# A change to a kernel

A Trainium2 kernel in raw Bass. Each change is traced through the code before it is run; then its result is given, and at the end why.

## The inputs

From the reference program:

~~~python
D_MODEL = 1024
BATCH = 1
SEQ = 128
DEPTH = 2
DEC_BATCH = 1
DEC_SEQ = 256
PAST_LEN = 128
GRID_W = 64
D_CONV = 512
CONV_K = 31
N_HEADS = 8
QK_NOPE = 64
QK_ROPE = 32
QK_DIM = QK_NOPE + QK_ROPE
V_DIM = 64
Q_LORA = 256
KV_LORA = 128
N_GROUPS = 4
EXPERTS_PER_GROUP = 4
N_EXPERTS = N_GROUPS * EXPERTS_PER_GROUP
TOP_K_IN_GROUP = 2
D_EXPERT = 256
ROPE_BASE = 10000.0
Q_BLOCK = 128
EPS = 1e-6
IN_W = 2 * D_CONV + Q_LORA + KV_LORA + QK_ROPE + 2 * D_MODEL
kernel_name = 'hybrid_conv_mla_hmoe_diffusion_step'
~~~

The reference program's inputs, by name, type and shape:

~~~text
x_prompt: float32 [1, 128, 1024]
x_sample: float32 [1, 256, 1024]
cache_ckv: float32 [1, 2, 128, 128]
cache_krope: float32 [1, 2, 128, 32]
c: float32 [1, 1024]
c_ctx: float32 [1024]
w_ada: float32 [2, 1024, 6144]
b_ada: float32 [2, 6144]
norm1: float32 [2, 1024]
w_in: float32 [2, 1024, 3488]
q_lora_norm: float32 [2, 256]
w_uq: float32 [2, 256, 768]
kv_lora_norm: float32 [2, 128]
w_ukv: float32 [2, 128, 1024]
q_norm: float32 [2, 96]
k_norm: float32 [2, 96]
w_o: float32 [2, 512, 1024]
conv_dw: float32 [2, 31, 512]
conv_dw_b: float32 [2, 512]
conv_ln_g: float32 [2, 512]
conv_ln_b: float32 [2, 512]
w_pw2: float32 [2, 512, 1024]
w_out: float32 [2, 1024, 1024]
norm2: float32 [2, 1024]
w_group: float32 [2, 1024, 4]
b_group: float32 [2, 4]
w_expert: float32 [2, 1024, 16]
b_expert: float32 [2, 16]
w1: float32 [2, 16, 1024, 256]
w3: float32 [2, 16, 1024, 256]
w2: float32 [2, 16, 256, 1024]
~~~

## The kernel

This version passes the check below. Parts that the changes do not touch are left out, as marked.

~~~python
from contextlib import ExitStack
import numpy as np
import concourse.bass as bass
from concourse import mybir
F32 = mybir.dt.float32
I32 = mybir.dt.int32
F32R = mybir.dt.float32r
ALU = mybir.AluOpType
ACT = mybir.ActivationFunctionType
AX_X = mybir.AxisListType.X
P = 128
LAYERS = 2
D = 1024
KD = D // P
CTX, LAT, PAST = 128, 256, 128
TOK = CTX + LAT
# ... lines 17 to 20 left out
DC = 512
KC = DC // P
# ... lines 23 to 30 left out
GROUPS, EPG = 4, 4
# ... lines 32 to 37 left out
Z_W = U_W - 2 * HALF
Z_LAT = CTX + HALF
UNIT = 2048
SLOTS = 6
ADA_UNITS = 6 * D * KD // UNIT
ADA_FIRST = 2 * D * KD // UNIT
# ... lines 44 to 53 stand in the diff
    if l == 0:
        out = []
        for b in range(FIRST_STEPS):
            out += [("first", b), ("first", FIRST_STEPS + b)]
            if b < 2:
                out.append(("lat", b))
        out.append(("glu", 0))
        for c in range(1, KC):
# ... lines 62 to 70 stand in the diff
    nxt = iter(range(ADA_FIRST))
    for name in ("wo", "pw2"):
        for c in range(2):
            out += [(name, c), ("next", next(nxt))]
    for c in range(4):
        out.append(("wout", c))
        out += [("next", next(nxt)) for _ in range(NEXT_WOUT[c])]
    assert not list(nxt)
    return out
PRE = [[e for e in pre_stream(l) if l < LAYERS - 1 or e[0] != "next"] for l in range(LAYERS)]
PRE_AT = [{e: n for n, e in enumerate(units)} for units in PRE]
PRE_UNITS = [len(units) for units in PRE]
PRE_BASE = [sum(PRE_UNITS[:l]) for l in range(LAYERS + 1)]
PAIR = 2
PAIRS = GROUPS // PAIR
PAIR_EXPERTS = PAIR * EPG
PAIR_UNITS = 3 * PAIR_EXPERTS
SPLIT = [e for e in PRE[0] if e[0] in ("lat", "glu", "gate", "wo", "pw2", "wout")]
# ... lines 89 to 91 left out
MOE_PLACES = 4
# ... lines 93 to 113 left out
C_ID, C_ONE, C_TRI, C_SLOT, C_FOLD, C_ROPE, C_ORD, C_ADA = 0, 128, 256, 384, 512, 544, 544 + 64, 544 + 68
# ... lines 115 to 121 left out
BACK_BANKS = (2, 3, 6, 7, 0, 1, 4, 5)
# ... lines 123 to 139 left out
def adas_after(l, kind, c):
    n = PRE_AT[l][(kind, c)] + 1
    out = []
    while n < PRE_UNITS[l] and PRE[l][n][0] in ("ada", "next"):
        out.append(PRE[l][n])
        n += 1
    return out
# ... lines 147 to 174 left out
def pre_jobs():
    jobs = []
    def add(name, index, taker, bank=None):
        if bank is None:
            bank = add.next
            add.next = (add.next + 1) % add.banks
        jobs.append((name, index, bank, taker))
    add.next, add.banks = 0, ADA_BANK
    add("ss", 0, "act")
    for t in range(TT):
        add("lat", t, "dve", 4 + t)
    for c in range(KC):
        add("glu_a", c, "dve")
        add("glu_b", c, "act")
        if c == LATT_AFTER:
# ... lines 190 to 215 left out
    add.next, add.banks = 0, ADA_BANK
# ... lines 217 to 238 left out
    for _k, (_n, _i, _, _) in enumerate([j for j in JOBS if j[3] == _who]):
# ... lines 240 to 244 left out
def build(nc, wpre, wmoe, x0, cond, par_in, const_in, x_out, ckv_out, kr_out):
    ctx = ExitStack()
    with ctx:
# ... lines 248 to 253 left out
        def place(name, n, dt=F32, at=None):
            assert name not in names
            names.add(name)
            if at is None:
                at = region(n)
            return nc.alloc_sbuf_tensor_at(name, [P, n], dt, offset=at)[:, :]
# ... lines 260 to 278 left out
        rs = place("rs", Z_W, at=rs_at)
# ... lines 280 to 283 left out
        kr_at = region(KT * ROPE)
        kr = v3(place("kr", KT * ROPE, at=kr_at), KT)
# ... lines 286 to 293 stand in the diff
        h_lo = v3(place("h_lo", KD * TOK, F32R), KD)
        XW = TOK + 2
# ... lines 296 to 304 left out
        conv_at = region(KC * (U_W + Z_W) + 16)
        hrow_lo = v3(place("hrow_lo", TT * D, F32R, at=conv_at), TT)
        srow = v3(place("srow", 2 * P, F32R, at=conv_at + 4 * TT * D), 2)
        assert TT * D + 2 * P <= KC * (U_W + Z_W) + 16
        u = v3(place("u", KC * U_W, at=conv_at), KC)
        z = v3(place("z", KC * Z_W, at=up32(conv_at + 4 * KC * U_W)), KC)
        cT_hi = v3(place("cT_hi", KC * TOK, F32R, at=conv_at), KC)
# ... lines 312 to 379 left out
        low = sm(TT)
# ... lines 381 to 396 left out
        most = sm(4)
        assert at[0] <= SMALL
        rt_at = [0]
        def rt(n):
            rt_at[0] += n
            return route_rows[:, rt_at[0] - n:rt_at[0]]
        tmp16 = rt(TT * 16)
        rms = rt(TT)
        inv = rt(TT)
# ... lines 406 to 412 stand in the diff
        ones = const[:, C_ONE:C_ONE + P]
        tri = const[:, C_TRI:C_TRI + P]
# ... lines 415 to 422 left out
        dw = pf("dw").rearrange("p (c n) -> p c n", c=KC)
# ... lines 424 to 431 left out
        set_up = sem("set_up")
# ... lines 433 to 461 left out
        psum_full = sem("psum_full")
        taken = {"act": sem("psum_taken_by_act"), "dve": sem("psum_taken_by_dve")}
        sq_ready = sem("sq_ready")
        squares_added = sem("squares_added")
# ... lines 466 to 487 left out
        routed = sem("routed")
# ... lines 489 to 501 left out
        back_full = sem("back_full")
        x_moe = sem("x_moe")
# ... lines 504 to 508 left out
        def value_of(eng, e):
            return e if isinstance(e, int) else eng.snap(e)
        def moe_slot(l, m):
            return pre_slot(l, PRE_UNITS[l] + m)
        def landed16(eng, done):
            return value_of(eng, done * (16 * (PAIR_UNITS // SLOTS)))
        def turns_in(l, n):
# ... lines 516 to 526 stand in the diff
        def wait_full(eng, l, name, index=0):
            eng.wait_ge(psum_full, l * len(FULL_JOBS) + (FULL[(name, index)] + 1))
        def wait_taken(eng, l, name, index=0):
            who, n = TAKEN[(name, index)]
            eng.wait_ge(taken[who], l * N_TAKEN[who] + (n + 1))
        def wait_weighed(eng, l, n):
            p, t = divmod(n, TT)
            if t == TT - 1:
                wait_full(eng, l, "oT", p)
            else:
                eng.wait_ge(pv_done, l * (H // 2) * (TT - 1) + (p * (TT - 1) + t + 1))
        def ps_of(name, index=0):
            return ps[:, JOBS[JOB[(name, index)]][2], :]
        def splits_before(eng, l, done):
            return value_of(eng, l * PRE_SPLITS + done * PAIR_UNITS)
        def wait_made(eng, base, n):
            eng.wait_ge(split_lo, base + (n + 2))
        def make_hi(eng, l, base, use16, n):
            at = PRE_AT[l][SPLIT[n]]
            eng.wait_ge(w_landed[pre_slot(l, at)], use16 + turns_in(l, at))
            earlier = [m for m in range(EARLY_SPLITS if n >= EARLY_SPLITS else 0, n) if place_of(m) == place_of(n)]
            if earlier:
                eng.wait_ge(split_used, base + (earlier[-1] + 1))
            nc.scalar.activation(w_hi[place_of(n)], slot(pre_slot(l, at)), ACT.Copy).then_inc(split_hi, 1)
        def make_lo(eng, l, base, n):
            eng.wait_ge(split_hi, base + (n + 1))
# ... lines 553 to 557 left out
        @block.sync
        def _(sp):
            sp.dma_start(cond_sb[:, :, :], cond).then_inc(loaded, 16)
# ... lines 561 to 568 stand in the diff
                    e = PRE[l][n]
                    if e in SPLIT_AT:
                        sp.wait_ge(split_lo, base + (SPLIT_AT[e] + 2))
                    else:
                        sp.wait_ge(raw_used, raw_base + sum(e not in SPLIT_AT for e in PRE[l][:n + 1]))
                for n in range(PRE_UNITS[l]):
                    if n >= SLOTS:
                        wait_read(n - SLOTS)
                    elif l > 0:
                        sp.wait_ge(split_lo, base + (n - SLOTS + 2))
                    sp.dma_start(slot(pre_slot(l, n)), wpre[PRE_BASE[l] + n]).then_inc(w_landed[pre_slot(l, n)], 16)
                def experts(i, pair, layers_first=False):
                    split_base = splits_before(sp, l, i)
                    for m in range(PAIR_UNITS):
# ... lines 583 to 585 left out
                        else:
                            sp.wait_ge(split_lo, split_base + (PRE_SPLITS + m - SLOTS + 2))
                        sp.dma_start(slot(at), wmoe[l, pair, m]).then_inc(w_landed[at], 16)
                experts(done, 0, layers_first=True)
                for pair in range(1, PAIRS):
                    experts(done + pair, pair)
                sp.wait_ge(routed, l + 1)
                n = passes(sp, l)
                with sp.If(n > 1):
                    with sp.Fori(1, n) as p:
                        with sp.Fori(0, PAIRS) as pair:
# ... lines 597 to 605 stand in the diff
        @block.gpsimd
        def _(pool):
            pool.dma_start(par, par_in[0]).then_inc(par_loaded, 16)
            for l in range(LAYERS):
                pool.wait_ge(squares_added, l + 1)
                settle(pool)
# ... lines 612 to 625 left out
                if l < LAYERS - 1:
                    pool.wait_ge(routed, l + 1)
                    pool.dma_start(par, par_in[l + 1]).then_inc(par_loaded, 16)
        @block.tensor
        def _(pe):
            mm = nc.tensor.matmul
            held = []
            def first(ins):
                if held:
                    ins.then_inc(held.pop(0), 1)
                return ins
# ... lines 637 to 649 left out
            def split_product(out, lhs, rhs, start=True, stop=True, await_chunk=None):
                n = len(lhs)
                for i, ((lh, ll), (rh, rl)) in enumerate(zip(lhs, rhs)):
                    if await_chunk is not None:
                        await_chunk(i)
                    for j, (a, b) in enumerate(((lh, rh), (lh, rl), (ll, rh))):
                        m = mm(out, a, b, start=(start and i == 0 and j == 0), stop=(stop and i == n - 1 and j == 2))
                        if i == 0 and j == 0:
                            first(m)
                return m
            def ada_rows_of(w, u, units):
                w = v3(w, KD)
                at = COND_AT - 2 * u
                for c in range(2):
                    for j in range(4):
                        m = mm(ps[32 * j:32 * j + 32, ADA_BANK, 0:ADA_COLS], condp[:, 2 * j + c, at:at + 32], w[:, 2 * j + c, :],
                               start=(u == 0 and c == 0), stop=(u == units - 1 and c == 1))
                        if c == 0 and j == 0:
                            first(m)
                return m
            def ada_columns(batches):
                pe.wait_ge(ada_taken, batches)
                for c in range(2):
                    m = mm(ps[:, ADA_BANK, c * 32:(c + 1) * 32], ada_rows[:, c * P:(c + 1) * P], fold, start=True, stop=True)
                    if c == 0:
                        first(m)
# ... lines 676 to 683 stand in the diff
                    j = JOB[(name, index)]
                    bank = JOBS[j][2]
                    earlier = [(n, i) for n, i, b, _ in JOBS[:j] if b == bank][-1:] + ([source] if source else [])
# ... lines 687 to 694 left out
                def split_unit(kind, c, chunks, width=None):
# ... lines 696 to 698 left out
                    hi, lo = (v3(a[place_of(n)][:, 0:used], chunks) for a in (w_hi, w_lo))
                    return lambda a, b: [(hi[:, d, a:b], lo[:, d, a:b]) for d in range(chunks)]
                def pairs(hi, lo, chunks, a, b):
                    return [(hi[:, d, a:b], lo[:, d, a:b]) for d in range(chunks)]
                def first_rows(b, k):
                    if k == 0:
                        pe.wait_ge(adaT_taken, b)
                    m = ada_rows_of(raw_unit("first", k * FIRST_STEPS + b), k, 2)
# ... lines 707 to 709 left out
                def ada(entry):
                    kind, n = entry
                    first_unit, end = ADA_PARTS[kind]
                    w = raw_unit(kind, n)
                    if n == first_unit:
                        pe.wait_ge(adaT_taken, batches_before(l, kind))
                        if kind == "next":
                            wait_taken(pe, l, "pT", max(i for i in range(SCORES) if TURN_BANKS[i % 3] == ADA_BANK))
                        else:
                            pe.wait_ge(x_moe, done * KD + (BACK_BANKS.index(ADA_BANK) + 1))
                    m = ada_rows_of(w, n - first_unit, end - first_unit)
                    if n == end - 1:
                        m.then_inc(ada_full, 1)
# ... lines 723 to 730 stand in the diff
                    for t in range(TT):
                        m = split_product(outs[t][:, 0:LAT_W], pairs(h_hi, h_lo, KD, t * P, (t + 1) * P)[c:c + 1],
                                          w[c % 4:c % 4 + 1], start=(c == 0), stop=(c == KD - 1))
                        if c == KD - 1:
                            m.then_inc(psum_full, 1)
                    if c % 4 == 3:
                        held.append(split_used)
                if l == 0:
                    first_rows(0, 0)
                    square_sum()
                    first_rows(0, 1)
                    ada_columns(1)
                    outs = [begin("lat", t) for t in range(TT)]
# ... lines 744 to 746 left out
                        ada_columns(b + 1)
                        latent(2 * b - 2, outs)
                        latent(2 * b - 1, outs)
# ... lines 750 to 759 stand in the diff
                        if c == LAT_ADA:
                            for e in adas_after(l, "lat", 1):
                                ada(e)
                tokens = pairs(h_hi, h_lo, KD, 0, TOK)
                for c in range(KC):
                    w = split_unit("glu", c, KD)
                    for half, name in enumerate(("glu_a", "glu_b")):
                        out = begin(name, c)
                        split_product(out[:, 0:TOK], w(half * P, (half + 1) * P), tokens).then_inc(psum_full, 1)
                    held.append(split_used)
                    for e in adas_after(l, "glu", c):
                        ada(e)
                    if c == LATT_AFTER:
                        for n in range(3):
                            out = begin("latT", n, source=("lat", TT - 1))
                            transposes(out, [cq[:, t, n * P:(n + 1) * P] if n < 2 else ckv[:, t, :] for t in range(TT)]
                                       ).then_inc(psum_full, 1)
# ... lines 777 to 779 left out
                for tap in range(TAPS):
                    for j in range(QUADS):
# ... lines 782 to 784 left out
                        if tap == TAPS - 1:
                            m.then_inc(psum_full, 1)
                w = raw_unit("uq", 0)
                for j in range(2 * TT):
# ... lines 789 to 791 left out
                    product(out[:, 0:n], [cqT[:, c, t * P:(t + 1) * P] for c in range(2)],
                            [w[:, c * H * QK + half * n:c * H * QK + (half + 1) * n] for c in range(2)]
                            ).then_inc(psum_full, 1)
                held.append(raw_used)
                w = raw_unit("ukv", 0)
                for t in range(KT):
                    for half, name in enumerate(("k", "v")):
                        out = begin(name, t, source=("latT", 2))
                        product(out[:, 0:512], [ckvT[:, t * P:(t + 1) * P]], [w[:, half * 512:(half + 1) * 512]]
                                ).then_inc(psum_full, 1)
# ... lines 802 to 806 left out
                m.then_inc(psum_full, 1)
                for c in range(KD):
                    w = split_unit("gate", c, KD)
                    for half in range(2):
                        out = begin("gate", 2 * c + half)
                        split_product(out[:, 0:TOK], w(half * P, (half + 1) * P), tokens).then_inc(psum_full, 1)
# ... lines 813 to 818 left out
                product(out[:, 0:Z_W], [ones] * KC, [z[:, c, :] for c in range(KC)]).then_inc(psum_full, 1)
                for n, (name, tiles) in enumerate((("qT", TT), ("kT", KT))):
                    pe.wait_ge(qk_ready, l * 2 + (n + 1))
                    for hd in range(H):
                        out = begin(name, hd)
                        transposes(out[0:QK, :], [q[:, t, hd, :] if n == 0 else k[:, t, hd, :] for t in range(tiles)]
                                   ).then_inc(psum_full, 1)
                    if n == 0:
                        out = begin("var")
                        pe.wait_ge(z_squared, l + 1)
                        product(out[:, 0:Z_W], [ones] * KC, [u[:, c, HALF:HALF + Z_W] for c in range(KC)]
                                ).then_inc(psum_full, 1)
                        ada_columns(batches_before(l, "ada") + 1)
                def scores(i):
# ... lines 833 to 836 left out
                    product(out[:, 0:n], [qT[0:QK, hd, t * P:(t + 1) * P]], [keys]).then_inc(psum_full, 1)
                def turn_probs(i):
                    hd, t = score_of(i)
                    out = begin("pT", i)
                    if TURN_BANKS[i % 3] == ADA_BANK and i < 3:
                        pe.wait_ge(adaT_taken, batches_before(l, "ada") + 1)
# ... lines 843 to 845 left out
                    m.then_inc(psum_full, 1)
                def weigh(n):
# ... lines 848 to 857 left out
                    m.then_inc(psum_full if t == TT - 1 else pv_done, 1)
                def wo_ahead(c):
                    n = SPLIT_AT[("wo", 0)]
                    hi, lo = (v3(a[place_of(n)], 4) for a in (w_hi, w_lo))
# ... lines 862 to 870 left out
                hi, lo = (v3(a[place_of(n)], 4)[:, 3, :] for a in (w_hi, w_lo))
                wait_taken(pe, l, "oT", 3)
                for c in range(4):
                    a, b = c * P, (c + 1) * P
                    split_product(ps_of("wo", c)[:, 0:TOK], [(hi[:, a:b], lo[:, a:b])], pairs(oT_hi, oT_lo, 4, 0, TOK)[3:],
                                  start=False).then_inc(psum_full, 1)
# ... lines 877 to 879 left out
                def widen(name, n, rhs, await_first=None):
                    w = split_unit(name, n, len(rhs))
                    for c in range(4):
# ... lines 883 to 885 left out
                        split_product(out[:, 0:TOK], w(c * P, (c + 1) * P), rhs).then_inc(psum_full, 1)
# ... lines 887 to 892 left out
                transposes(out, [shift_flat[:, b * P:(b + 1) * P].bitcast(F32) for b in range(2)]).then_inc(psum_full, 1)
# ... lines 894 to 896 left out
                def turn_rows(c):
                    out = begin("hrow", c)
                    pe.wait_ge(xa_ready, l * KD + (c + 1))
                    transposes(out, [xa[:, c, t * P:(t + 1) * P] for t in range(TT)]).then_inc(psum_full, 1)
# ... lines 901 to 920 left out
                for c in range(KD):
# ... lines 922 to 925 left out
                    split_product(out[:, 0:TOK], w(half * P, (half + 1) * P), tokens,
                                  await_chunk=(lambda i: pe.wait_ge(merged, l * KD + (i + 1))) if c == 0 else None
                                  ).then_inc(psum_full, 1)
# ... lines 929 to 933 left out
                logit_tile(6, 0, True).then_inc(psum_full, 1)
# ... lines 935 to 938 left out
                pe.wait_ge(sq_ready, l * 2 * KD + 2 * KD)
                for t in range(TT):
                    m = mm(out[:, t:t + 1], h[:, KD - 1, t * P:(t + 1) * P], ones[:, 0:1], start=False, stop=(t == TT - 1))
                m.then_inc(psum_full, 1)
# ... lines 943 to 954 left out
                m.then_inc(psum_full, 1)
# ... lines 956 to 964 left out
                m.then_inc(psum_full, 1)
                assert not held
                pe.wait_ge(routed, l + 1)
# ... lines 968 to 970 left out
                if l < LAYERS - 1:
                    pe.wait_ge(adaT_taken, batches_before(l, "next") + 1)
# ... lines 973 to 1003 left out
                def pair_round(i, leads, last):
# ... lines 1005 to 1007 left out
                    def up(e, half):
# ... lines 1009 to 1013 left out
                        if half == 0:
                            if e < 2:
                                pe.wait_ge(x_moe, i * KD + (BACK_BANKS.index(2 + e) + 1))
                            else:
                                pe.wait_ge(hm_ready, ex0 + (e - 1))
                        hi, lo = v3(w_hi[m % MOE_PLACES], 4), v3(w_lo[m % MOE_PLACES], 4)
# ... lines 1020 to 1026 left out
                    def turn(e):
                        pe.wait_ge(hm_ready, ex0 + (e + 1))
                        if e == 0:
                            pe.wait_ge(x_moe, i * KD + KD)
# ... lines 1031 to 1034 left out
                    def down(e):
# ... lines 1036 to 1040 left out
                        hi, lo = v3(w_hi[m % MOE_PLACES], 2), v3(w_lo[m % MOE_PLACES], 2)
# ... lines 1042 to 1059 left out
                    if leads:
                        pe.wait_ge(cw_ready, pe.snap(i + PAIRS))
# ... lines 1062 to 1087 left out
                    for c in range(BACK_EARLY, KD):
                        bank = BACK_BANKS[c]
# ... lines 1090 to 1099 left out
                with pe.Fori(0, n) as p:
                    i0 = pe.snap(done + p * PAIRS)
                    pe.wait_ge(x_moe, i0 * KD + KD)
                    place_sums(i0)
                    for quarter in range(QUARTERS):
# ... lines 1105 to 1110 stand in the diff
            count = [0]
            def chain(ins):
                count[0] += 1
                ins.then_inc(act_order, 1)
                act.wait_ge(act_order, count[0])
            def rewind():
                if count[0]:
                    act.sem_clear(act_order)
                    count[0] = 0
# ... lines 1120 to 1138 stand in the diff
                    hi(1 if l > 0 else 0)
                    for c in range(KD):
                        if l > 0 and c == 0 or l == 0 and c % 2 == 0:
# ... lines 1142 to 1146 left out
                        if l == 0 and c == 3:
                            hi(1)
                norm()
                hi(2)
                for t in range(TT):
                    wait_full(act, l, "lat", t)
                    src = ps_of("lat", t)
# ... lines 1154 to 1156 left out
                chain(af(unused[:, TT * LAT_W:TT * LAT_W + ROPE], pf("cache_kr"), ACT.Square, accum_out=kr_ss[:, TT:TT + 1]))
# ... lines 1158 to 1172 left out
                for j in range(2 * TT):
# ... lines 1174 to 1177 left out
                    elif n_sq == 0:
                        wait_taken(act, l, "glu_a", KC - 1)
# ... lines 1180 to 1210 left out
                af(rs[:, :], ps_of("var")[:, 0:Z_W], ACT.Sqrt, bias=eps[:, 0:1], scale=1.0 / DC).then_inc(taken["act"], 1)
# ... lines 1212 to 1266 left out
                for c in range(KD):
# ... lines 1268 to 1272 left out
                    af(h[:, c, :], x[:, c, :], ACT.Square).then_inc(sq_ready, 1)
# ... lines 1274 to 1277 left out
                wait_full(act, l, "ss", 1)
                af(rms, ps_of("ss", 1)[:, 0:TT], ACT.Sqrt, bias=eps[:, 0:1], scale=1.0 / D).then_inc(taken["act"], 1)
                for c in range(HROW_EARLY, KD):
                    rows_top(c)
                act.wait_ge(routed, l + 1)
# ... lines 1283 to 1292 left out
                def make_hi_of(i):
                    mbase = act.snap(splits_before(act, l, i) + PRE_SPLITS)
                    m16 = act.snap(landed16(act, i))
                    def hi(m):
                        act.wait_ge(w_landed[moe_slot(l, m)], m16 + turns_in(l, PRE_UNITS[l] + m))
                        act.wait_ge(split_used, mbase + (m - MOE_PLACES + 1))
                        af(w_hi[m % MOE_PLACES], slot(moe_slot(l, m)), ACT.Copy).then_inc(split_hi, 1)
                    return hi
                def pair_round(i, last):
                    hi = make_hi_of(i)
# ... lines 1303 to 1320 left out
                    def total(n):
# ... lines 1322 to 1324 left out
                    for kind, n in pair_steps(last):
# ... lines 1326 to 1329 left out
                        elif kind != "weights":
                            {"split": hi, "places": places, "gate": silu, "turn": hT, "sum": total}[kind](n)
                with act.Fori(0, n) as p:
                    i0 = act.snap(done + p * PAIRS)
                    hi = make_hi_of(i0)
                    hi(0)
# ... lines 1336 to 1338 left out
                    hi(1)
                    gathered(i0, 2)
                    gathered(i0, 3)
                    act.wait_ge(ex_in, act.snap(i0 + PAIRS))
                    af(exo, ex, ACT.Exp).then_inc(ex_out, PAIRS)
# ... lines 1344 to 1349 stand in the diff
            vs = nc.vector.tensor_scalar
            stt = nc.vector.scalar_tensor_tensor
            copy = nc.vector.tensor_copy
            count = [0]
            def mark(ins):
                count[0] += 1
                ins.then_inc(dve_order, 1)
                return count[0]
            def chain(ins):
                mark(ins)
                dve.wait_ge(dve_order, count[0])
            def rewind():
                dve.wait_ge(dve_order, count[0])
                dve.sem_clear(dve_order)
                count[0] = 0
# ... lines 1365 to 1371 stand in the diff
            mark(vs(oh_r[:, TT, :], const[:, 0:GROUPS], 0.0, None, ALU.mult))
            rewind()
            def ada_copy(batches):
                dve.wait_ge(ada_full, batches)
                copy(ada_rows, ps[:, ADA_BANK, 0:ADA_COLS]).then_inc(ada_taken, 1)
            def ada_finish(batches, out, bias, units):
                dve.wait_ge(adaT_full, batches)
                src = ps[:, ADA_BANK, 0:64].rearrange("p (c u s) -> p c u s", c=2, s=2)[:, :, 0:units, :]
                vt(out.rearrange("p (u c) s -> p c u s", c=2), src,
                   bias.rearrange("p (u c) -> p c u", c=2).unsqueeze(3).broadcast_to([P, 2, units, 2]), ALU.add
                   ).then_inc(adaT_taken, 1)
            def first_finish(b):
                dve.wait_ge(adaT_full, b + 1)
                src = ps[:, ADA_BANK, 0:64].rearrange("p (c u s) -> p c u s", c=2, s=2)[:, :, 0:2, :]
                out = mod[:, 0:2 * ADA_FIRST, :].rearrange("p (k b c) s -> p b c k s", k=2, c=2)[:, b]
                bias = const[:, C_ADA:C_ADA + 2 * ADA_FIRST].rearrange("p (k b c) -> p b c k", k=2, c=2)[:, b]
# ... lines 1388 to 1407 stand in the diff
                               pf(name)[:, a:b].unsqueeze(2).broadcast_to([P, b - a, 2]), ALU.add, ALU.mult)
                def first_gain(b):
# ... lines 1410 to 1416 left out
                else:
                    dve.wait_ge(adaT_taken, batches_before(l, "ada"))
# ... lines 1419 to 1421 left out
                def norm(below):
                    wait_taken(dve, l, "ss", 0)
                    chain(nc.vector.reciprocal(rs[:, 0:TOK], rs[:, 0:TOK]))
# ... lines 1425 to 1456 left out
                for t in range(TT):
# ... lines 1458 to 1460 left out
                    copy(kr[:, t, :], src[:, QL + KVL:QL + KVL + ROPE]).then_inc(taken["dve"], 1)
# ... lines 1462 to 1534 left out
                vt(hs4, hs4, kr_ss.unsqueeze(2).broadcast_to([P, KT, H]), ALU.add).then_inc(head_summed, 1)
# ... lines 1536 to 1580 left out
                dve.wait_ge(adaT_taken, batches_before(l, "ada") + 1)
# ... lines 1582 to 1587 left out
                def copy_pT(i):
# ... lines 1589 to 1592 left out
                    copy(probsT[:, i % TURNED, 0:n], ps_of("pT", i)[:, 0:n]).then_inc(taken["dve"], 1)
# ... lines 1594 to 1622 left out
                for c in range(KC):
                    dve.wait_ge(cT_hi_done, l * KC + (c + 1))
# ... lines 1625 to 1643 left out
                for c in range(KD):
                    wait_full(dve, l, "pw2", c)
                    vt(gates[:, c, :], gates[:, c, :], ps_of("pw2", c)[:, 0:TOK], ALU.mult).then_inc(taken["dve"], 1)
                    wait_taken(dve, l, "pw2", c)
                    vt(gates[:, c, :], gates[:, c, :], gates[:, KD + c, :], ALU.add).then_inc(sum_raw, 1)
                    if c:
                        finish_sum(c - 1)
                    if c % 4 == 3:
                        if c == KD - 1:
                            finish_sum(c)
                        lo(next(splits))
# ... lines 1655 to 1659 left out
                mark(copy(xa[:, :, TOK:XW], shift2))
                for c in range(KD):
                    if l < LAYERS - 1 and c == KD - 2:
                        ada_copy(batches_before(l, "next") + 1)
                    if l < LAYERS - 1 and c == KD - 1:
                        ada_finish(batches_before(l, "next") + 1, mod[:, 0:2 * ADA_FIRST, :],
                                   pf("b_ada")[:, 2 * (ADA_UNITS - ADA_FIRST):2 * ADA_UNITS], ADA_FIRST)
# ... lines 1667 to 1673 stand in the diff
                                ALU.mult, ALU.add)
                    m.then_inc(taken["dve"], 1)
                    wait_taken(dve, l, "wout", c)
                    for st, (a, b) in enumerate(((0, CTX), (CTX, TOK))):
                        m = vs(xa[:, c, a:b], x[:, c, a:b], amp[:, 1, c, st:st + 1], None, ALU.mult)
                    m.then_inc(xa_ready, 1)
                    if c % 2:
# ... lines 1681 to 1687 stand in the diff
                mark(vs(rms_flat, const[:, 0:TT * P], 0.0, None, ALU.mult))
                dve.wait_ge(dve_order, count[0])
                top = rms_rows.rearrange("p t (j n) -> p t j n", j=QUADS)
                mark(copy(top[:, 0, :, 0:3:2], rms[:, 0:1].unsqueeze(2).broadcast_to([P, QUADS, 2])))
                for t in range(1, TT):
                    mark(copy(top[:, t, :, 3:6:2], rms[:, t:t + 1].unsqueeze(2).broadcast_to([P, QUADS, 2])))
                dve.wait_ge(dve_order, count[0])
                mark(lower(top[:, 0, :, 1], rms[:, 0:1].broadcast_to([P, QUADS]), top[:, 0, :, 0]))
                mark(lower(top[:, 1:TT, :, 4], rms[:, 1:TT].unsqueeze(2).broadcast_to([P, TT - 1, QUADS]), top[:, 1:TT, :, 3]))
                def b4(a):
                    return a.unsqueeze(2).broadcast_to([P, TT, 4])
                def one_hot(dst, src, m):
                    chain(vt(tie, src, b4(m), ALU.is_ge))
                    chain(stt(tie, tie, -8.0, order4.unsqueeze(1).broadcast_to([P, TT, 4]), ALU.mult, ALU.add))
                    chain(nc.vector.tensor_reduce(low, tie, AX_X, ALU.min))
                    return vt(dst, tie, b4(low), ALU.is_equal)
                wait_full(dve, l, "lg")
                src = ps_of("lg")[:, 0:(TT + 2) * NR].rearrange("p (t n) -> p t n", n=NR)
                chain(vt(lshift, src[:, TT:TT + 2, :], pf("route_b").unsqueeze(1).broadcast_to([P, 2, NR]), ALU.add))
                for t in range(TT):
                    m = stt(lg[:, t, :], src[:, t, :], inv[:, t:t + 1], lshift[:, min(t, 1), :], ALU.mult, ALU.add)
# ... lines 1709 to 1711 left out
                chain(nc.vector.tensor_reduce(best, g_lg, AX_X, ALU.max))
# ... lines 1713 to 1718 left out
                mark(vt(tie, rank[:, 0:TT, :], oh_g, ALU.mult))
                nc.vector.tensor_reduce(most[:, 0:1], rank[:, TT, :], AX_X, ALU.max).then_inc(taken["dve"], 1)
                dve.wait_ge(dve_order, count[0])
                mark(nc.vector.tensor_reduce(pos, tie, AX_X, ALU.add))
# ... lines 1723 to 1731 stand in the diff
                def make_pick(g):
                    for b in range(PAIR):
                        for t in range(TT):
# ... lines 1735 to 1737 left out
                def choose(i0):
                    mark(vt(ex[:, :, 0:4], g_lg, b4(best), ALU.subtract))
                    for t in range(TT):
                        own = tmp16[:, t * 16:(t + 1) * 16].rearrange("p (e g) -> p e g", e=EPG)
                        mark(vt(own, lg[:, t, GROUPS:NR].rearrange("p (g e) -> p e g", g=GROUPS),
                                oh_g[:, t, :].unsqueeze(1).broadcast_to([P, EPG, GROUPS]), ALU.mult))
                    dve.wait_ge(dve_order, count[0])
                    chain(nc.vector.tensor_reduce(e_own.rearrange("p t e -> p (t e)"),
                                                  tmp16.rearrange("p (n g) -> p n g", g=GROUPS), AX_X, ALU.add))
                    chain(nc.vector.tensor_reduce(m1, e_own, AX_X, ALU.max))
                    chain(one_hot(oh_1, e_own, m1))
                    chain(stt(e_rest, oh_1, -3.0e38, e_own, ALU.mult, ALU.add))
                    chain(nc.vector.tensor_reduce(m2, e_rest, AX_X, ALU.max))
                    vt(ex[:, :, 4], m2, m1, ALU.subtract).then_inc(ex_in, PAIRS)
                def weigh_experts(i0):
                    chain(one_hot(oh_2, e_rest, m2))
                    dve.wait_ge(ex_out, dve.snap(i0 + PAIRS))
# ... lines 1755 to 1762 left out
                    vt(cwr[:, :, 0:EPG], cw, cw2, ALU.add).then_inc(cw_ready, PAIRS)
                def weighed(i):
                    dve.wait_ge(cwg_full, i + 1)
                    copy(cwg, ps[:, 7, FE:FE + PAIR * (EPG + 1)].rearrange("p (b n) -> p b n", b=PAIR)).then_inc(cwg_taken, 1)
# ... lines 1767 to 1776 left out
                def pair_round(i, pair, last):
# ... lines 1778 to 1796 left out
                    def total(n):
# ... lines 1798 to 1808 left out
                    for c, bank in enumerate(BACK_BANKS):
                        dve.wait_ge(back_full, i * KD + (c + 1))
                        for st, (a, b) in enumerate(((0, CTX), (CTX, TOK))):
                            m = stt(x[:, c, a:b], ps[:, bank, a:b], mod[:, 40 + c, st:st + 1], x[:, c, a:b],
                                    ALU.mult, ALU.add)
                        m.then_inc(x_moe, 1)
                    dve.wait_ge(x_moe, i * KD + 2 * KD)
                with dve.Fori(0, n) as p:
                    i0 = dve.snap(done + p * PAIRS)
# ... lines 1818 to 1828 left out
                    weighed(i0)
                    for pair in range(PAIRS):
# ... lines 1831 to 1836 stand in the diff
def _unit(a):
    out = np.zeros((P, UNIT), np.float32)
    out[:, :a.shape[1]] = a
    return out[None]
def _pre_units(w, l):
    w_in = w["w_in"][l]
    i0, i3 = 2 * DC, 2 * DC + LAT_W
    glu = w_in[:, :i0].reshape(D, 2, KC, P).transpose(0, 2, 1, 3).reshape(D, i0)
# ... lines 1845 to 1847 left out
    by = {"lat": np.concatenate([_unit(latent[:, n]) for n in range(2)]), "glu": _fold(glu, 256),
          "gate": _fold(w_in[:, i3:], 256), "uq": _unit(_fold(w["w_uq"][l], H * QK)[0]), "ukv": _unit(ukv),
          "pw2": _fold(w["w_pw2"][l], 512), "wo": _fold(w["w_o"][l], 512), "wout": _fold(w["w_out"][l], 256),
          "ada": _fold(w["w_ada"][l], ADA_COLS), "first": _fold(w["w_ada"][l], ADA_COLS), "next": _fold(w["w_ada"][(l + 1) % LAYERS], ADA_COLS)}
    return np.stack([by[kind][n] for kind, n in PRE[l]])
# ... lines 1853 to 1910 left out
~~~

## The check

Each version is built for the chip and then run in the instruction-level simulator with its race detector on. The run must end, and the outputs must be finite and agree with the reference within bounds. A version can fail by a data race, a semaphore race, a deadlock, NaN or inf, wrong values, a read of memory that it has not written, or a refusal by the build. The simulator fills memory that was never written with NaN and refuses most reads of bytes that still belong to an earlier tile.

## Change 1, to the kernel above

~~~diff
--- before.py
+++ after.py
@@ -44,10 +44,11 @@
 ADA_COLS = UNIT // KD
 FIRST_STEPS = ADA_FIRST // 2
 GATE_ADAS = [(1, 2, 2, 2, 2, 2, 1, 1), (1,) * KD]
-ADA_AHEAD = 3
+ADA_AHEAD = 5
+LAT_ADA = 3
+SQUARES_ALONE = KD - 2
 ADA_BANK = 7
 COND_AT = 32 - 2
-LAT_ADA = 3
 NEXT_WOUT = (1, 1, 2, 0)
 def pre_stream(l):
     ada = iter([("ada", n) for n in range(ADA_FIRST, ADA_UNITS)])
@@ -62,9 +63,8 @@
             out += [("glu", c), next(ada)]
         out += [("uq", 0), ("ukv", 0)]
     else:
-        out = [next(ada) for _ in range(ADA_AHEAD)] + [("lat", 0), ("lat", 1), next(ada)]
-        for c in range(KC):
-            out += [("glu", c), next(ada)]
+        out = [("lat", 0)] + [next(ada) for _ in range(ADA_AHEAD)] + [("lat", 1), next(ada)]
+        out += [("glu", 0), ("glu", 1), ("glu", 2), next(ada), ("glu", 3), next(ada)]
         out += [("uq", 0), ("ukv", 0)]
     for c in range(KD):
         out += [("gate", c)] + [next(ada) for _ in range(GATE_ADAS[l][c])]
@@ -286,8 +286,8 @@
         route_rows = place("route_rows", KT * ROPE, at=kr_at)
         small = place("small", SMALL)
         eps = place("eps", 2)
-        counts = place("counts", 2 * LAYERS + 1, I32)
-        rounds, before = counts[0:1, 0:LAYERS], counts[0:1, LAYERS:2 * LAYERS + 1]
+        counts = place("counts", LAYERS, I32)
+        rounds = counts[0:1, 0:LAYERS]
         h_hi_at = region(KD * TOK)
         h_hi = v3(place("h_hi", KD * TOK, F32R, at=h_hi_at), KD)
         probsT = v3(place("probsT", TURNED * TOK, at=h_hi_at + 4 * (KD - TURNED) * TOK), TURNED)
@@ -406,7 +406,6 @@
         lshift = v3(rt(2 * NR), 2)
         cwr = v3(rt(TT * (EPG + 1)), TT)
         cwg = v3(rt(PAIR * (EPG + 1)), PAIR)
-        prev = rt(1)
         assert rt_at[0] <= KT * ROPE
         ps = ctx.enter_context(nc.psum_tensor("ps", [P, 8, 512], F32))
         ident = const[:, C_ID:C_ID + P]
@@ -516,11 +515,8 @@
             return 16 * ((PRE_BASE[l] + n) // SLOTS + 1)
         def settle(eng):
             eng.sem_inc(settled, 1)
-        def rounds_before(eng, l):
-            if l == 0:
-                return 0
-            settle(eng)
-            return eng.value_load(before[0:1, l:l + 1], min_val=0, max_val=3 * PAIRS * LAYERS)
+        def rounds_after(eng, done, n):
+            return eng.snap(done + n * PAIRS)
         def passes(eng, l):
             settle(eng)
             return eng.value_load(rounds[0:1, l:l + 1], min_val=1, max_val=3)
@@ -561,8 +557,8 @@
             sp.dma_start(const[:, :], const_in).then_inc(loaded, 16)
             sp.dma_start(x[:, :, :], x0).then_inc(x_loaded, 16)
             sp.wait_ge(set_up, 1)
+            done = 0
             for l in range(LAYERS):
-                done = rounds_before(sp, l)
                 base = splits_before(sp, l, done)
                 raw_base = PRE_BASE[l] - l * PRE_SPLITS
                 def wait_read(n):
@@ -597,9 +593,9 @@
                             experts(done + p * PAIRS + pair, pair)
                 with sp.Else():
                     pass
-            total = rounds_before(sp, LAYERS)
+                done = rounds_after(sp, done, n)
             for c in range(0, KD, 2):
-                sp.wait_ge(x_moe, total * KD + (c + 2))
+                sp.wait_ge(x_moe, done * KD + (c + 2))
                 sp.dma_start(x_out[:, c:c + 2, :], x[:, c:c + 2, :]).then_inc(x_stored, 16)
             sp.wait_ge(x_stored, 16 * KD // 2)
             sp.wait_ge(ckv_stored, 32 * LAYERS)
@@ -676,8 +672,8 @@
                 m.then_inc(adaT_full, 1)
             pe.wait_ge(loaded, 32)
             pe.wait_ge(condp_ready, 1)
+            done = 0
             for l in range(LAYERS):
-                done = rounds_before(pe, l)
                 base = splits_before(pe, l, done)
                 base16 = landed16(pe, done)
                 def begin(name, index=0, source=None):
@@ -723,8 +719,13 @@
                     held.append(raw_used)
                 def square_sum():
                     out = begin("ss", 0)
+                    for c in range(SQUARES_ALONE):
+                        pe.wait_ge(sq_ready, l * 2 * KD + (c + 1))
+                        m = mm(out[:, 0:TOK], ones, h[:, c, :], start=(c == 0), stop=False)
+                        if c == 0:
+                            first(m)
                     pe.wait_ge(squares_added, l + 1)
-                    mm(out[:, 0:TOK], ones, rs[:, 0:TOK], start=True, stop=True).then_inc(psum_full, 1)
+                    mm(out[:, 0:TOK], ones, rs[:, 0:TOK], start=False, stop=True).then_inc(psum_full, 1)
                 def latent(c, outs):
                     w = split_unit("lat", c // 4, 4, LAT_W)(0, LAT_W)
                     pe.wait_ge(h_ready, l * KD + (c + 1))
@@ -750,10 +751,9 @@
                     latent(KD - 2, outs)
                     latent(KD - 1, outs)
                 else:
-                    for e in PRE[l][:ADA_AHEAD - 1]:
+                    square_sum()
+                    for e in adas_after(l, "lat", 0):
                         ada(e)
-                    square_sum()
-                    ada(PRE[l][ADA_AHEAD - 1])
                     outs = [begin("lat", t) for t in range(TT)]
                     for c in range(KD):
                         latent(c, outs)
@@ -1105,6 +1105,7 @@
                         gather(i0, quarter)
                     for pair in range(PAIRS):
                         pair_round(pe.snap(i0 + pair) if pair else i0, pair == 0, pair == PAIRS - 1)
+                done = rounds_after(pe, done, n)
         @block.scalar
         def _(act):
             af = nc.scalar.activation
@@ -1120,19 +1121,19 @@
             act.wait_ge(loaded, 32)
             af(cond_sb[:, :, :], cond_sb[:, :, :], ACT.Silu).then_inc(cond_ready, 1)
             act.wait_ge(set_up, 1)
+            done = 0
             for l in range(LAYERS):
-                done = rounds_before(act, l)
                 base = splits_before(act, l, done)
                 base16 = landed16(act, done)
                 act.wait_ge(x_loaded, 16)
                 def hi(n):
                     make_hi(act, l, base, base16, n)
                 def norm():
+                    if l > 0:
+                        hi(0)
                     for c in range(KD):
                         act.wait_ge(x_moe, done * KD + (c + 1))
                         af(h[:, c, :], x[:, c, :], ACT.Square).then_inc(sq_ready, 1)
-                    if l > 0:
-                        hi(0)
                     wait_full(act, l, "ss", 0)
                     af(rs[:, 0:TOK], ps_of("ss", 0)[:, 0:TOK], ACT.Sqrt, bias=eps[:, 0:1],
                        scale=1.0 / D).then_inc(taken["act"], 1)
@@ -1344,6 +1345,7 @@
                     hi(2)
                     for pair in range(PAIRS):
                         pair_round(act.snap(i0 + pair) if pair else i0, pair == PAIRS - 1)
+                done = rounds_after(act, done, n)
         @block.vector
         def _(dve):
             vt = nc.vector.tensor_tensor
@@ -1365,7 +1367,7 @@
             mark(nc.vector.memset(eps[:, 0:1], EPS))
             mark(nc.vector.memset(eps[:, 1:2], EPS * QK))
             chain(nc.vector.memset(condp[:, :, :], 0.0))
-            nc.vector.memset(before, 0).then_inc(set_up, 1)
+            nc.vector.memset(rounds, 0).then_inc(set_up, 1)
             dve.wait_ge(loaded, 32)
             dve.wait_ge(cond_ready, 1)
             copy(condp[:, :, COND_AT:COND_AT + 2], cond_sb[:, :, :]).then_inc(condp_ready, 1)
@@ -1388,20 +1390,18 @@
                 vt(out, src, bias.unsqueeze(3).broadcast_to([P, 2, 2, 2]), ALU.add).then_inc(adaT_taken, 1)
             dve.sem_inc(split_lo, 1)
             dve.sem_inc(x_moe, KD)
+            done = 0
             for l in range(LAYERS):
-                done = rounds_before(dve, l)
                 base = splits_before(dve, l, done)
-                def add_squares(which, c):
-                    dve.wait_ge(sq_ready, l * 2 * KD + (which * KD + c + 1))
+                def add_squares(c):
+                    dve.wait_ge(sq_ready, l * 2 * KD + (KD + c + 1))
                     m = vt(rs[:, 0:TOK], h[:, 0, :] if c == 1 else rs[:, 0:TOK], h[:, c, :], ALU.add)
-                    if which == 1 and c == KD - 2:
+                    if c == KD - 2:
                         m.then_inc(sums_ready, 1)
-                    elif c < KD - 1:
+                    else:
                         chain(m)
-                    else:
-                        m.then_inc(squares_added, 1)
-                for c in range(1, KD):
-                    add_squares(0, c)
+                dve.wait_ge(sq_ready, l * 2 * KD + KD)
+                vt(rs[:, 0:TOK], h[:, KD - 2, :], h[:, KD - 1, :], ALU.add).then_inc(squares_added, 1)
                 dve.wait_ge(par_loaded, l * 16 + 16)
                 def gain(which, name, a=0, b=KD):
                     return stt(amp[:, which, a:b, :], mod[:, 24 * which + 8 + a:24 * which + 8 + b, :], 1.0,
@@ -1667,7 +1667,7 @@
                     if 3 <= c < HROW_EARLY + 3:
                         rows_rest(c - 3)
                     if c > 1:
-                        add_squares(1, c - 1)
+                        add_squares(c - 1)
                     wait_full(dve, l, "wout", c)
                     for st, (a, b) in enumerate(((0, CTX), (CTX, TOK))):
                         m = stt(x[:, c, a:b], ps_of("wout", c)[:, a:b], mod[:, 16 + c, st:st + 1], x[:, c, a:b],
@@ -1681,7 +1681,6 @@
                         for n in splits:
                             lo(n)
                             break
-                mark(copy(prev[0:1, :], before[0:1, l:l + 1]))
                 wait_taken(dve, l, "ss", 1)
                 mark(nc.vector.reciprocal(inv, rms))
                 mark(nc.vector.reciprocal(cwr[:, :, EPG], rms))
@@ -1723,9 +1722,7 @@
                 wait_taken(dve, l, "rank")
                 chain(vs(most[:, 1:2], most[:, 0:1], float(P), 1.0, ALU.is_gt, ALU.add))
                 chain(stt(most[:, 2:3], most[:, 0:1], float(2 * P), most[:, 1:2], ALU.is_gt, ALU.add))
-                mark(copy(rounds[0:1, l:l + 1], most[0:1, 2:3]))
-                chain(stt(low[0:1, 0:1], most[0:1, 2:3], float(PAIRS), prev[0:1, :], ALU.mult, ALU.add))
-                copy(before[0:1, l + 1:l + 2], low[0:1, 0:1]).then_inc(routed, 1)
+                copy(rounds[0:1, l:l + 1], most[0:1, 2:3]).then_inc(routed, 1)
                 dve.wait_ge(routed, l + 1)
                 n = passes(dve, l)
                 rewind()
@@ -1831,6 +1828,7 @@
                         pair_round(dve.snap(i0 + pair) if pair else i0, pair, pair == PAIRS - 1)
                     chain(vs(pos, pos, -float(P), None, ALU.add))
                     rewind()
+                done = rounds_after(dve, done, n)
 def _fold(w, cols):
     kk, n = w.shape
     return w.reshape(kk // P, P, n // cols, cols).transpose(2, 1, 0, 3).reshape(n // cols, P, kk // P * cols)
~~~

### Trace

**1. Hunks, in order.**
- Constants: `ADA_AHEAD` 3→5, `LAT_ADA` moved but still 3, new `SQUARES_ALONE = KD - 2` = 6.
- `pre_stream`, layer 1: new unit order, which alters slots and the `w_landed`, `raw_used` and `split_lo` sequence.
- `counts` shrinks to 2 int32. `before` and `prev` go.
- `rounds_before` (a load) becomes `rounds_after` (register arithmetic). `done` starts at 0 on sp, pe, act and dve, and is updated at each layer's end.
- sp: the final x_out wait uses `done`.
- pe: `square_sum` takes six squares straight from `h` and the rest from `rs`. Layer 1 runs it before the adas.
- act: `hi(0)` moves ahead of the squares in layer 1.
- dve: memset of `rounds`; one add for squares 6 and 7; `add_squares(c)` serves the second half only; `copy(rounds...)` now carries `routed`.

**2. Unit count.** `ADA_FIRST` = 2·1024·8/2048 = 8 and `ADA_UNITS` = 24, so the iterator holds 16 adas. The new order takes 5+1+1+1 = 8 before the gates, and `GATE_ADAS[1]` takes 8. The old order took 3+1+4 = 8. The total is unchanged, so `PRE_UNITS` and the bases are too. The split order lat0, lat1, glu0..3 still matches `PRE[0]`.

**3. PE consumption in layer 1.** Units are 0 lat0, 1–5 ada, 6 lat1, 7 ada, 8–10 glu0–2, 11 ada, 12 glu3, 13 ada. `adas_after(l, "lat", 0)` yields units 1–5 and stops at lat1. At c = 3 `adas_after(l, "lat", 1)` yields unit 7. After glu0 and glu1 it yields nothing, after glu2 unit 11, after glu3 unit 13. Every ada is consumed once, in stream order.

**4. Can the slots lock up?** There are six. Units 0–5 need only late MoE low parts (`base + (n - SLOTS + 2)`, base−4 for n = 0). Unit 6 calls `wait_read(0)`, so `split_lo >= base + 2`: the low part of lat0. Unit 7 waits for raw unit 1, unit 8 for raw unit 2, unit 11 for raw unit 5, whose held increment rides on the first lat matmul. Unit 12 waits for the low part of lat1. PE reaches each without needing the unit being freed.

There is a new edge. Act's `hi(1 if l > 0 else 0)` after the norm now needs unit 6 landed, hence DVE's `lo(0)`. In the old order lat1 was unit 4 and landed without it. If `lo(0)` followed DVE work needing act's `h_hi` chunk 0, the engines would block each other. The lines placing `lo(0)` in layer 1 are left out. Its input is available early, because `hi(0)` now precedes the squares; no printed line shows a cycle. This stays open.

**5. Is `w_hi[place_of(0)]` free when `hi(0)` runs early?** `make_hi` with n = 0 has an empty `earlier`, so no `split_used` wait. Previously `x_moe >= done*KD + 8` stood before it. Now the guards are lat0's landing and act's program order. Act's last MoE `hi(23)` waited for `split_used` at 20 units, so units 20–23 could still be read. Act then runs the remaining `pair_steps`, including "sum" steps whose waits are left out, as is `place_of`. The test `range(EARLY_SPLITS if n >= EARLY_SPLITS else 0, n)` leaves early splits out when it looks for the earlier user of a later split's place, but the addresses are not printed. This is possible exposure, not shown.

**6. PSUM bank of `ss`.** `add.next` starts at 0, so job 0 takes bank 0. It is `BACK_BANKS` index 4, read by DVE in the last round before x_moe reaches its fifth count. The old single matmul waited for `squares_added`, which implied all eight. The new first matmul waits for `sq_ready` at l·16 + 1, which implies only the first, bank 2. Does `begin` wait for bank 0? It derives `earlier`, empty for job 0, and the rest is left out. `ada` has an explicit x_moe wait for its bank and does not use `begin`. A missing wait would be a write against a DVE read of one bank; the PSUM rule in the Trainium skill makes that a collision. The printed lines do not settle it.

**7. Sum arithmetic.** c = 0 has `start=True`, c = 1..5 `start=False`, then `rs` = h6 + h7 with `stop=True`. All eight squares enter once into bank 0. Ada groups in between use bank 7, so the open groups never share a bank; the Trainium skill limits `first_mm` clearing to the bank and quadrants written. Operands are legal: `ones` against fp32 `h` already appears in the second square sum, and N = 384 fits a bank. `first(m)` on c = 0 takes at most one held increment, and the last matmul carries only `psum_full`.

**8. Ordering of h and rs.** PE waits `sq_ready` per chunk. DVE waits l·16 + 8, then adds; `squares_added` gates PE's read. Act's Sqrt into `rs` waits for `ss` full, so PE has read its six chunks of `h` and `rs` by then. DVE's reciprocal waits for `ss` taken. Removing the seven-add chain removes no needed wait, since only one DVE write remains. Pool's `squares_added` count still rises once a layer.

**9. Second half.** Calls are `add_squares(c-1)` for c = 2..7, so c = 1..6. The last hits `c == KD - 2` and increments `sums_ready`; the others chain. The dropped `c == KD-1` branch is not reached.

**10. Round counts.** `most[:, 2:3]` is chained before `copy(rounds...).then_inc(routed, 1)`, so its read is ordered. DVE itself waits `routed` before `passes`, and the others wait it before theirs. `rounds` has columns 0 and 1, both zeroed before `set_up`. With n = 1: done is 0, 2, 4, and sp's last wait is 4·8 + 8 = 40, against 8 preset plus 4·8 = 40. With n = 3 in layer 0, done = 6, the same as the former `before`. `done` is assigned after each loop, outside its body.

**11. Dropped waits.** `prev` and the chained `low` product had no other printed reader. The next `rewind` still waits for all marks. Fewer `settle` calls are made; no printed wait reads `settled`.

**12. Weighing.** The numbers, counts and layouts close. Three places rest on unprinted lines: `begin`'s bank wait, the place of split 0, and DVE's `lo(0)`. The riskiest new access is the early matmul into bank 0, which the printed `begin` lines alone do not close. If one fails, a data race is likeliest, then a deadlock. No printed line proves a fault, so the forecast is that the version passes, with moderate confidence.

Verdict before the run: it passes the check (chance of passing: 66 in 100).

### Result

The version failed with a data race.

~~~text
PsumBankConflict: PSUM bank conflict (core 0): DVE READ(ps) and the earlier PE WRITE(ps) both use PSUM bank 0, partitions 0-31, and nothing orders them: the earlier instruction is PE instruction #2531 and engine DVE is only synchronized with PE instructions through #2518.
Prior Instruction I-4470 :  PE Matmult wait:S[sq_ready]>=17 out=[dt.float32@ps_set:[[4096, 128], [1, 384]]] in=[dt.float32@gates_73_set:[[6144, 128], [1, 384]], dt.float32@const_52_set+128:[[628, 128], [1, 128]]] start_tensor_calc=True stop_tensor_calc=False tile_size=(128, 128) tile_position=(0, 0) 
Current Instruction I-10821 : DVE TensorScalarPtr wait:S[back_full]>=R[DVE_tmp_10740] out=[dt.float32@x_50_set+1536:[[3072, 128], [1, 128]]] in=[dt.float32@ps_set:[[4096, 128], [1, 128]], dt.float32@mod_57_set+88:[[96, 128], [1, 1]], dt.float32@x_50_set+1536:[[3072, 128], [1, 128]]] op0=AluOpType.mult reverse0=False op1=AluOpType.add reverse1=False apply_transpose=False is_tensor_scalar_addr=False is_scalar_tensor_tensor=True is_tensor_tensor_scan=False negate_second_output=False 
~~~

## Trying a fix

Step 6 raised this fault. PE #2531 waits only for `sq_ready>=17`, the first square of layer 1, while DVE reads bank 0 at `x+1536`, chunk 4, with `mod+88`. The first matmul needs the fifth `x_moe` count, so the wait belongs before the `SQUARES_ALONE` loop.

~~~diff
--- before.py
+++ after.py
@@ -720,4 +720,5 @@
                 def square_sum():
                     out = begin("ss", 0)
+                    pe.wait_ge(x_moe, done * KD + (BACK_BANKS.index(JOBS[JOB[("ss", 0)]][2]) + 1))
                     for c in range(SQUARES_ALONE):
                         pe.wait_ge(sq_ready, l * 2 * KD + (c + 1))
~~~

The wait is for `done * KD + 5`, which DVE reaches after its bank 0 reads; layer 0 meets it through the preset 8. DVE needs only `back_full` increments that PE issued earlier, so no cycle is added there. The `lat` banks remain behind `squares_added`. The early `hi(0)` had already run before the reported matmul. The unprinted place of `lo(0)` and a hidden later fault are the remaining risks, so passing is likely. Chance of passing: 86 in 100.

The patched version passed the check.

The run confirms that the `x_moe` wait cures the fault, though the patched version was not run on a chip. It adds no order beyond need: every matmul of `square_sum` writes bank 0, so none of them may start before DVE has read that bank. The chunk matmuls may still run beside DVE's reads of banks that come after bank 0 in `BACK_BANKS`.

## Why change 1 failed

The deciding rule is the one on the PSUM page of the Trainium skill: two engines that use one bank and quadrant must be ordered. Before the change the only matmul waited for `squares_added`, hence for all eight squares and all eight `x_moe` counts. A chip could be harmed (not run): overlapping accesses raise `PSUM_COLLISION` by that page, and by the code an early start overwrites the sum that DVE still needs.

The trace in hindsight. Step 6 had the right pair, bank and counts, then asked "Does `begin` wait for bank 0?" and left it open. Step 12 then forecast a pass. That weighed a hoped-for wait above a chain already traced.

Printed code leaned the other way. `begin` takes its predecessors from `JOBS[:j]`, empty for `ss`, with no `source`; that list holds this layer's jobs, not the MoE round. The `ada` code carries its own `x_moe` wait for `BACK_BANKS.index(ADA_BANK) + 1`. Step 8 holds for what it covers, `h`, `rs` and DVE's add, but that cover reaches bank 0 only for a matmul that waits for at least the fifth square.

Step 7 is also loose: in layer 1 `square_sum` runs before the adas, so no ada group falls between its matmuls.

The doubts in steps 4 and 5 concern lines that the patched version keeps; the simulator reported no race and no deadlock there. The printed lines alone do not settle those doubts.

To carry over. When one matmul that waited for a whole result is split into matmuls that wait per chunk, check that the waits ahead of the first of them, taken together, still cover the last reader on another engine of the PSUM bank and quadrants it writes, the previous phase's reader included.
